# A change to a kernel

A Trainium2 kernel in raw Bass. Each change is traced through the code before it is run; then its result is given, and at the end why.

## The inputs

From the reference program:

~~~python
D_MODEL = 1024
BATCH = 1
SEQ = 256
DEPTH = 2
CTX_LEN = 256
GRID_W = 64
RMS_EPS = 1e-6
L2_EPS = 1e-6
ROPE_THETA = 10000.0
Q_BLOCK = 128
HEAD_DIM = 64
ATTN_SCALE = HEAD_DIM ** -0.5
DIFF_HEADS = 4
DIFF_V_DIM = 2 * HEAD_DIM
GQA_Q_HEADS = 8
GQA_KV_HEADS = 2
GQA_REP = GQA_Q_HEADS // GQA_KV_HEADS
DIFF_QK_W = DIFF_HEADS * 2 * HEAD_DIM
DIFF_V_W = DIFF_HEADS * DIFF_V_DIM
GQA_Q_W = GQA_Q_HEADS * HEAD_DIM
GQA_KV_W = GQA_KV_HEADS * HEAD_DIM
ATTN_SPLIT_IDX = (DIFF_QK_W, 2 * DIFF_QK_W, 2 * DIFF_QK_W + DIFF_V_W,
                  2 * DIFF_QK_W + DIFF_V_W + GQA_Q_W,
                  2 * DIFF_QK_W + DIFF_V_W + GQA_Q_W + GQA_KV_W)
ATTN_IN_W = 2 * DIFF_QK_W + DIFF_V_W + GQA_Q_W + 2 * GQA_KV_W
ATTN_OUT_W = DIFF_V_W + GQA_Q_W
GDN_HEADS = 8
GDN_HEAD_DIM = 128
GDN_W = GDN_HEADS * GDN_HEAD_DIM
GDN_CONV_K = 4
GDN_CONV_LEFT = 2
GDN_CHUNK = 64
GDN_IN_W = 4 * GDN_W + 4 * GDN_HEADS
FFN_HIDDEN = -(-8 * D_MODEL // (3 * 256)) * 256
~~~

The reference program's inputs, by name, type and shape:

~~~text
x: float32 [1, 256, 1024]
c: float32 [1, 1024]
ctx: float32 [1, 256, 1024]
c_ctx: float32 [1024]
ada_w: float32 [2, 1024, 6144]
ada_b: float32 [2, 6144]
norm_g: float32 [2, 4, 1024]
attn_w_in: float32 [1, 1024, 2304]
attn_w_out: float32 [1, 1024, 1024]
diff_lambda: float32 [1, 4, 64]
diff_subln_g: float32 [1, 128]
gqa_qk_g: float32 [1, 2, 64]
gdn_w_in: float32 [1, 1024, 4128]
gdn_conv_w: float32 [1, 4, 3072]
gdn_a_log: float32 [1, 2, 8]
gdn_dt_bias: float32 [1, 2, 8]
gdn_norm_g: float32 [1, 128]
gdn_w_out: float32 [1, 1024, 1024]
ffn_w_gate_up: float32 [2, 1024, 5632]
ffn_w_down: float32 [2, 2816, 1024]
~~~

## The kernel

This version passes the check below. Parts that the changes do not touch are left out, as marked.

~~~python
from contextlib import ExitStack
import numpy as np
import concourse.bass as bass
from concourse import mybir
F32 = mybir.dt.float32
F32R = mybir.dt.float32r
BF16 = mybir.dt.bfloat16
ALU = mybir.AluOpType
ACT = mybir.ActivationFunctionType
AXIS_X = mybir.AxisListType.X
P = 128
D = 1024
KT = D // P
CTX, LAT = 256, 256
T = CTX + LAT
STREAMS = ((0, CTX), (CTX, T))
GRID_W = 64
ROPE_THETA = 10000.0
RMS_EPS = 1e-6
L2_EPS = 1e-6
HEAD = 64
DIFF_HEADS = 4
# ... lines 23 to 27 left out
FFN = 2816
FT = FFN // P
# ... lines 30 to 32 left out
BLOCK = 32
C_IDENT, C_ONES, C_TRIF, C_TRIB = 0, 128, 256, 384
# ... lines 35 to 43 left out
def shape_tables():
# ... lines 45 to 50 left out
    low, high = i[q == 0], i[q == 1]
# ... lines 52 to 55 left out
    rows, cols = (n // GRID_W).astype(np.float32), (n % GRID_W).astype(np.float32)
# ... lines 57 to 71 left out
ADA_TILES = 2
# ... lines 73 to 77 left out
ADA_BATCHES = ((0, 4), (4, 12), (12, 18), (18, 24))
# ... lines 79 to 86 left out
             + [(kind, h) for h in range(GH) for kind in "qz"])
WHOLE_AT = 1 + 2 * GH
# ... lines 89 to 94 stand in the diff
    return [u for u, s in enumerate(QK_TILES) if QKV_STEPS.index(s) == n - (2 if u in NORMED else 1)]
def key_tile(tile):
# ... lines 97 to 127 left out
def ada_turns(n):
    first, last = ada_edges(n)
    before = [ada_batch(n) - 1] if first and ada_batch(n) > 1 else []
    return before, [0] if last and ada_batch(n) == 0 else []
def stream():
    out = [("ada", n) for n in ada_after("start", 0)]
    for n, (kind, t) in enumerate(QKV_STEPS):
# ... lines 135 to 137 left out
    out += [("attout", m) for m in range(KT)] + [("ada", a) for a in gap("gap0")]
    for layer in range(2):
        if layer:
# ... lines 141 to 150 stand in the diff
             gdn_w_out, ffn_w_gate_up, ffn_w_down, tables, out):
    with ExitStack() as stack:
        def sem(name):
            return stack.enter_context(nc.semaphore(name))
        top = [(nc.sbuf_base + 31) // 32 * 32]
        def at(name, shape, dtype, offset):
            return nc.alloc_sbuf_tensor_at(name, [P] + shape, dtype, offset=offset)[:]
# ... lines 158 to 162 left out
        N_RAW, N_SPLIT = 8, 3
        xT = place("xT", [KT, T])
        H_BASE = top[0]
        h_both = place("h_both", [2, KT, T], F32R)
        h_hi, h_lo = h_both[:, 0], h_both[:, 1]
        W_BASE = top[0]
        h_work = at("h_work", [KT, T], F32, H_BASE + KT * T * 4)
        w_raw = [place(f"w_raw{n}", [KT, P]) for n in range(N_RAW)]
        w_lo = [at(f"w_lo{n}", [KT, P], F32R, W_BASE + n * KT * P * 4) for n in range(N_RAW)]
        W_HI_BASE = top[0]
        w_hi = [place(f"w_hi{n}", [KT, P], F32R) for n in range(N_SPLIT)]
        BIG = top[0]
# ... lines 175 to 181 left out
        ada_bias = place("ada_bias", [2 * 6 * KT])
        mods = place("mods", [2, 6, KT, 2])
# ... lines 184 to 189 stand in the diff
        tab = place("tab", [C_N])
        TAIL = top[0] - (C_N - C_KEEP) * 4
# ... lines 192 to 198 left out
        ident, ones = tab[:, C_IDENT:C_IDENT + P], tab[:, C_ONES:C_ONES + P]
# ... lines 200 to 202 left out
        eps, one = tab[:, C_EPS:C_EPS + 1], tab[:, C_ONE:C_ONE + 1]
        tok = at("tok", [4, D], F32, BIG)
# ... lines 205 to 212 stand in the diff
        probs = at("probs", [PROB_RING, 2, T], F32, BIG + 55296)
        probsT = at("probsT", [2, 2, 4, P], F32, BIG + 16384)
        o_sb = at("o_sb", [KT, T], F32, BIG + 71680)
        o_sq = at("o_sq", [T], F32, BIG + 88064)
        qk_n = at("qk_n", [3, T], F32, BIG + 71680)
        qk_sq = at("qk_sq", [2, T], F32, BIG + 77824)
        qk_cosed = at("qk_cosed", [2, LAT], F32, BIG + 81920)
        qk_sined = at("qk_sined", [2, LAT], F32, BIG + 83968)
# ... lines 221 to 227 stand in the diff
        q_fm = at("q_fm", [GH, LAT], F32, BIG + 32768)
        z_fm = at("z_fm", [GH, LAT], F32, BIG + 40960)
        gram = [at(f"gram{d}", [4 * GH, P], F32, BIG + 49152 + 16384 * d) for d in range(2)]
# ... lines 231 to 252 left out
        read_rstd = at("read_rstd", [2, 2 * LAT], F32, BIG + 24576)
        def norm_views(name, offset):
            return (at(name + "_rstd", [T], F32, offset), at(name + "_sq", [4, T], F32, offset + 2048),
# ... lines 256 to 267 stand in the diff
        done_at = {}
        products_done = sem("products_done")
        evacuated = [sem(f"evacuated{n}") for n in range(8)]
        raw_in = [sem(f"raw_in{n}") for n in range(N_RAW)]
        w_hi_ready, w_lo_ready = sem("w_hi_ready"), sem("w_lo_ready")
        tables_in, rows_in, tok_in = sem("tables_in"), sem("rows_in"), sem("tok_in")
        act_chain, dve_chain, pool_chain = sem("act_chain"), sem("dve_chain"), sem("pool_chain")
        silu_ready, ada_cleared = sem("silu_ready"), sem("ada_cleared")
        lam_sums, lam_exps, lam_ready = sem("lam_sums"), sem("lam_exps"), sem("lam_ready")
        rows_ready, mods_ready = sem("rows_ready"), sem("mods_ready")
# ... lines 278 to 280 left out
        y_acc_ready, x_updated = sem("y_acc_ready"), sem("x_updated")
# ... lines 282 to 284 left out
        act_hi_ready, act_lo_ready = sem("act_hi_ready"), sem("act_lo_ready")
# ... lines 286 to 292 left out
        blocks_in, blocks_masked = sem("blocks_in"), sem("blocks_masked")
        steps_done = sem("steps_done")
        key_sums_ready, key_norms, unit_gates = sem("key_sums_ready"), sem("key_norms"), sem("unit_gates")
        diagonals_in, inverse_in, turned_in = sem("diagonals_in"), sem("inverse_in"), sem("turned_in")
        diagonal_ready, turned_ready = sem("diagonal_ready"), sem("turned_ready")
        blocks_scaled = sem("blocks_scaled")
        cleared = sem("cleared")
        q_decayed, decay_masked = sem("q_decayed"), sem("decay_masked")
        v_end_ready, state_decayed = sem("v_end_ready"), sem("state_decayed")
# ... lines 302 to 308 stand in the diff
        where = {key: n for n, key in enumerate(chunks)}
        split_chunks = [key for key in chunks if key[0] != "ada" and key[0] != "gdnout"
                        and not (key[0] == "gdn" and key[1] in "qz")]
        split_no = {key: n for n, key in enumerate(split_chunks)}
        def ahead(key, stop=None):
            last = len(split_chunks) - 1 if stop is None else split_no[stop]
            return min(split_no[key] + 2, last)
# ... lines 316 to 318 left out
        for n, key in enumerate(chunks):
# ... lines 320 to 322 left out
        def wait_raw(eng, key):
            eng.wait_ge(raw_in[where[key] % N_RAW], landed[where[key]])
        def wait_product(eng, job):
            eng.wait_ge(products_done, done_at[job])
        def wait_evacuated(eng, job):
            bank, turn = turn_of[job]
            eng.wait_ge(evacuated[bank], turn)
        def release(ins, job):
            ins.then_inc(evacuated[turn_of[job][0]], 1)
# ... lines 332 to 338 stand in the diff
        def mod_col(layer, part, k, s):
            return mods[:, layer, part, k, s:s + 1]
# ... lines 341 to 356 left out
        CHUNKS = T // CHUNK
        LAT_CHUNK = CTX // CHUNK
        READS = GH // 2
        CONV_LEFT = 2
# ... lines 361 to 411 left out
        def rows(block, count=1):
            return slice(BLOCK * block, BLOCK * (block + count))
# ... lines 414 to 437 left out
        def gdn_tensor(pe, take, finish, project, project_together, project_whole, to_tokens, turn_rows):
# ... lines 439 to 467 left out
            FOUR = [(d, q) for q in range(2) for d in range(2)]
# ... lines 469 to 811 left out
        def gdn_vector(dve, link, split_to, take_mods):
# ... lines 813 to 960 left out
            for job in core_jobs():
                kind = job[0]
                if kind == "T32":
                    half = job[1]
                    for d, q in [(d, q) for q in range(2) for d in range(2)]:
# ... lines 966 to 971 left out
                        if q == d:
# ... lines 973 to 975 left out
                            last = nc.vector.tensor_tensor(
# ... lines 977 to 987 left out
                elif kind == "KQ":
# ... lines 989 to 991 left out
                    for d in range(2):
                        decay = attn_of(c, d, hq)
                        last = nc.vector.tensor_tensor(decay, shaped_as(units(bank(job)), decay), decay, ALU.mult)
                    release(last, job)
                elif kind == "KS":
# ... lines 997 to 999 left out
                    for i in range(4):
                        h = 4 * hq + i
                        last = nc.vector.scalar_tensor_tensor(
# ... lines 1003 to 1005 left out
                elif kind == "S":
# ... lines 1007 to 1011 left out
                    else:
                        dve.wait_ge(state_decayed, decayed_at[s, d, hq])
                        ins = nc.vector.tensor_tensor(state[:, slots, :], units(bank(job)), state[:, slots, :], ALU.add)
                    release(ins, job)
                elif kind == "O":
# ... lines 1017 to 1021 left out
                    else:
                        wait_evacuated(dve, ("O", s - 1, 1 - d, hq))
                        ins = nc.vector.tensor_tensor(dst, dst, units(bank(job)), ALU.add)
# ... lines 1025 to 1111 left out
        def _(pe):
            jobs = [0]
            def finish(ins, job):
                jobs[0] += 1
                done_at[job] = jobs[0]
                ins.then_inc(products_done, 1)
            def take(job, ring="work"):
                b = RINGS[ring][taken[ring] % len(RINGS[ring])]
                taken[ring] += 1
                if used[b]:
                    pe.wait_ge(evacuated[b], used[b])
                used[b] += 1
                turn_of[job] = (b, used[b])
                return banks[b]
# ... lines 1126 to 1133 left out
            def ada(ids):
                for n in ids:
# ... lines 1136 to 1143 left out
                    low, high = ADA_BATCHES[ada_batch(n)]
# ... lines 1145 to 1155 left out
            def three(dst, stationary, moving, kk, first, last, before=None):
                for k in kk:
                    if before:
                        before(k)
                    for a, b in ((0, 0), (0, 1), (1, 0)):
                        m = nc.tensor.matmul(dst, stationary(a, k), moving(b, k),
                                             start=(first and k == kk[0] and a == b == 0),
                                             stop=(last and k == kk[-1] and a == 1))
                return m
            def two(dst, w, both, k, start, stop):
                halves = dst.rearrange("p (b n) -> p b n", b=2)
                if stop:
                    nc.tensor.matmul(dst[:, 0:LAT], w(1, k), both[:, 0], start=False, stop=False)
                    return nc.tensor.matmul(halves, w(0, k), both, start=False, stop=True)
                nc.tensor.matmul(halves, w(0, k), both, start=start, stop=False)
                return nc.tensor.matmul(dst[:, 0:LAT], w(1, k), both[:, 0], start=False, stop=False)
# ... lines 1172 to 1176 left out
            def project_lat_together(keys):
                dsts = [take(key) for key in keys]
                ws = [weights(key) for key in keys]
                for k in range(KT):
                    pe.wait_ge(h_ready, 3 * KT + k + 1)
                    for key, dst, w in zip(keys, dsts, ws):
                        m = two(dst, w, h_both[:, :, k, CTX:T], k, k == 0, k == KT - 1)
# ... lines 1184 to 1194 stand in the diff
                             range(KT), True, True), job)
            def project_together(first_of, lo, keys, widths=(P, P), ring="work"):
                dsts = [take(key, ring)[0:width, lo:T] for key, width in zip(keys, widths)]
# ... lines 1198 to 1213 left out
            def project_gdn_out():
                tiles = 3
                dsts = [take(("y", 2, m))[:, CTX:T] for m in range(tiles)]
# ... lines 1217 to 1248 left out
            def post_norm(i):
                lo = first_out(i)
                pe.wait_ge(y_acc_ready, (i + 1) * KT)
                dst = take(("post", i), "side")
                finish(nc.tensor.matmul(dst[:, lo:T], ones, post_views[i][2][:, lo:T],
                                        start=True, stop=True), ("post", i))
# ... lines 1255 to 1259 left out
            def ffn(layer):
# ... lines 1261 to 1267 left out
                for n in range(1, 2 * FT):
                    if n >= len(together):
                        key = ("gate", layer, n)
                        if layer:
                            project_lat(key)
# ... lines 1273 to 1295 stand in the diff
                dst = take(("x", k))
                for t in range(4):
                    m = nc.tensor.transpose(dst[:, t * P:(t + 1) * P], tok[:, t, k * P:(k + 1) * P], ident)
# ... lines 1299 to 1331 left out
            def scores(n):
# ... lines 1333 to 1335 left out
                dsts = [take(("s", n, m), "att") for m in range(2)]
                for m in range(2):
                    half = slice(m * HEAD, (m + 1) * HEAD)
# ... lines 1339 to 1394 left out
            if LAST_SUB == 3:
                ada(ada_after("gap1", 1))
                pre_norm(2)
                ada(ada_after("gap1", 2))
                gdn_tensor(pe, take, finish, project, project_together, project_whole, to_tokens, turn_rows)
# ... lines 1400 to 1415 stand in the diff
            splits = [0]
            def link(ins):
                chain[0] += 1
                ins.then_inc(act_chain, 1)
                act.wait_ge(act_chain, chain[0])
            def split_to(n):
                while splits[0] <= n:
                    m = splits[0]
                    key = split_chunks[m]
                    if m >= N_SPLIT:
                        wait_product(act, split_job(split_chunks[m - N_SPLIT]))
                    wait_raw(act, key)
                    tiles, w = chunk_shape(key)
                    nc.scalar.activation(w_hi[m % N_SPLIT][:, 0:tiles, 0:w], raw_slot(key)[:, 0:tiles, 0:w],
                                         ACT.Copy).then_inc(w_hi_ready, 1)
                    splits[0] += 1
# ... lines 1432 to 1437 left out
            def pre_norm(i):
# ... lines 1439 to 1451 left out
                for k in range(KT + 1):
                    if k < KT:
                        act.wait_ge(pre_scaled, i * KT + k + 1)
                        for s in range(lo // CTX, 2):
                            a, b = STREAMS[s]
                            last = nc.scalar.activation(h_work[:, k, a:b], h_work[:, k, a:b],
                                                        ACT.Identity, scale=mod_col(layer, part + 1, k, s),
                                                        bias=mod_col(layer, part, k, s))
                        last.then_inc(h32_ready, 1)
                    for m in {0: [0], 1: []}.get(k, [k - 1]):
                        act.wait_ge(h32_ready, i * KT + m + 1)
                        nc.scalar.activation(h_hi[:, m, lo:T], h_work[:, m, lo:T], ACT.Copy).then_inc(h_hi_ready, 1)
                    if k == KT - 3:
                        split_to(ahead(FIRST_CHUNK[i]))
            def take_y(i, m):
                lo = first_out(i)
                wait_product(act, ("y", i, m))
# ... lines 1469 to 1478 stand in the diff
                for s in range(lo // CTX, 2):
# ... lines 1480 to 1489 stand in the diff
            def out_project(i, name):
                for m in range(KT):
                    split_out(split_to, i, m)
                    take_y(i, m)
            def ffn(layer):
                i = 2 * layer + 1
                lo = first_token(i)
                for n in range(2 * FT):
# ... lines 1498 to 1500 left out
                    if layer:
                        wait_product(act, key)
                        if n >= 4 and n % 2 == 0:
                            act.wait_ge(hidden_ready, n // 2 - 1)
                        nc.scalar.activation((a_tmp if n % 2 else s_tmp)[:, j % 2, 0:LAT], bank(key)[:, LAT:2 * LAT],
                                             ACT.Copy).then_inc(half_out, 1)
                        if n % 2:
                            wait_evacuated(act, ("gate", layer, n - 1))
# ... lines 1509 to 1516 stand in the diff
                            wait_evacuated(act, ("gate", layer, n - 3))
                        release(nc.scalar.activation(s_tmp[:, j % 2, lo:T], bank(key)[:, lo:T], ACT.Silu), key)
                    else:
                        wait_evacuated(act, key)
# ... lines 1521 to 1529 stand in the diff
                (rowsA[R_C + 8:R_C + 16, :], c.rearrange("b (k p) -> (b k) p", p=P)),
# ... lines 1531 to 1573 left out
            for n in range(len(ATT_UNITS) + TURN_LAG + 2):
                if n == SPLIT_OUT_AT:
                    split_to(ahead(("attout", 0)))
                if n < len(ATT_UNITS):
                    tile, qb = ATT_UNITS[n]
                    for m in range(2):
# ... lines 1580 to 1583 left out
                        release(nc.scalar.activation(probs[:, n % PROB_RING, m, 0:keys_of(qb)],
                                                     bank(("s", n, m))[:, 0:keys_of(qb)], ACT.Exp,
                                                     bias=stats[:, n % 4, m:m + 1],
                                                     accum_out=stats[:, n % 4, 2 + m:3 + m]), ("s", n, m))
                if TURN_LAG < n <= len(ATT_UNITS) + TURN_LAG and ATT_UNITS[n - TURN_LAG - 1][1] == 3:
                    tile = ATT_UNITS[n - TURN_LAG - 1][0]
                    src = bank(("o", tile))
# ... lines 1591 to 1616 left out
            if LAST_SUB == 3:
                pre_norm(2)
                gdn_scalar(act, link, split_to, rstd, preload_logs)
                out_project(2, "gdnout")
# ... lines 1621 to 1627 stand in the diff
            splits = [0]
            def link(ins):
                chain[0] += 1
                ins.then_inc(dve_chain, 1)
                dve.wait_ge(dve_chain, chain[0])
            def split_to(n):
                while splits[0] <= n:
                    m = splits[0]
                    key = split_chunks[m]
                    tiles, w = chunk_shape(key)
                    dve.wait_ge(w_hi_ready, m + 1)
                    nc.vector.tensor_tensor(w_lo[where[key] % N_RAW][:, 0:tiles, 0:w], raw_slot(key)[:, 0:tiles, 0:w],
                                            w_hi[m % N_SPLIT][:, 0:tiles, 0:w].bitcast(F32),
                                            ALU.subtract).then_inc(w_lo_ready, 1)
                    splits[0] += 1
            def take_mods(batch):
                low, high = ADA_BATCHES[batch]
# ... lines 1645 to 1648 left out
                src = bank(job)[:, 0:2 * tiles * (high - low)].rearrange("p (k g s) -> p g k s", k=tiles, s=2)
                bias = whole(ada_bias, 1).to_broadcast([P, high - low, tiles, 2])
# ... lines 1651 to 1660 left out
            def ada(ids):
                for n in ids:
                    before, after = ada_turns(n)
# ... lines 1664 to 1676 left out
            def pre_norm(i):
# ... lines 1678 to 1680 left out
                for k in range(KT + AHEAD):
                    if k < KT and i:
                        scale_x(i, k)
                    if k >= AHEAD:
# ... lines 1685 to 1688 left out
                        if m == KT - 4:
                            split_to(ahead(FIRST_CHUNK[i]))
# ... lines 1691 to 1703 stand in the diff
                    dve.wait_ge(y_acc_ready, i * KT + m)
                    nc.vector.tensor_tensor(acc, acc, sq, ALU.add).then_inc(y_acc_ready, 1)
            def post_norm(i):
                lo = first_out(i)
                wait_evacuated(dve, ("post", i))
                for k in range(KT + 1):
                    if k < KT:
                        nc.vector.tensor_tensor(y_views[i][:, k, lo:T], y_views[i][:, k, lo:T],
                                                post_views[i][0][:, lo:T], ALU.mult).then_inc(post_scaled, 1)
                    if k:
                        dve.wait_ge(post_scaled, i * KT + k)
                        nc.vector.tensor_tensor(xT[:, k - 1, lo:T], y_views[i][:, k - 1, lo:T], xT[:, k - 1, lo:T],
                                                ALU.add).then_inc(x_updated, 1)
            def ffn(layer):
                i = 2 * layer + 1
                lo = first_token(i)
                for n in range(2 * FT):
# ... lines 1721 to 1723 left out
                    if layer:
# ... lines 1725 to 1727 left out
                        if n % 2:
# ... lines 1729 to 1731 left out
                            dve.wait_ge(silu_out, n // 2 + 1)
                            nc.vector.tensor_tensor(a_tmp[:, j % 2, lo:T], part, s_tmp[:, j % 2, lo:T],
                                                    ALU.mult).then_inc(hidden_ready, 1)
                    elif n % 2:
                        wait_product(dve, key)
                        wait_evacuated(dve, ("gate", layer, n - 1))
                        if n >= 5:
                            dve.wait_ge(act_lo_ready, j - 1)
# ... lines 1740 to 1748 stand in the diff
                wait_product(dve, ("x", k))
                release(nc.vector.tensor_copy(xT[:, k, :], bank(("x", k))), ("x", k))
            for n, (cols, count) in enumerate(((colsA, R_N), (ada_bias, 2 * 6 * KT), (conv_cols, 4 * 3 * GH))):
                wait_product(dve, ("cols", n))
                release(nc.vector.tensor_copy(cols[:, 0:count], bank(("cols", n))[:, 0:count]), ("cols", n))
# ... lines 1754 to 1767 left out
            for n in range(len(QKV_STEPS) + 2):
# ... lines 1769 to 1772 left out
                if 0 < n <= len(QKV_STEPS) and QKV_STEPS[n - 1] in V_TILES:
# ... lines 1774 to 1776 left out
                    src = units(bank(job))
# ... lines 1778 to 1847 left out
            if LAST_SUB == 3:
# ... lines 1849 to 1851 left out
                for m in range(KT):
                    split_out(split_to, 2, m)
                    sum_y(2, m)
# ... lines 1855 to 1866 stand in the diff
            def link(ins):
                chain[0] += 1
                ins.then_inc(pool_chain, 1)
                pool.wait_ge(pool_chain, chain[0])
            def ffn(layer):
                lo = first_token(2 * layer + 1)
                for n in range(2 * FT):
# ... lines 1874 to 1881 stand in the diff
                                        ALU.subtract).then_inc(o_lo_ready, 1)
            for n in range(len(QKV_STEPS) + 2):
                for u in rotate_at(n):
                    if u in NORMED:
                        pool.wait_ge(qk_normed, NORMED.index(u) + 1)
# ... lines 1887 to 1900 left out
                pool.wait_ge(o_hi_ready, tile + 1)
                split_o(tile, o_sb[:, tile, :], 0)
# ... lines 1903 to 1908 stand in the diff
            def columns(w, lo, width=P):
                return w[:, lo:lo + width].rearrange("(k p) m -> p k m", p=P)
            def source(key):
                kind = key[0]
                if kind == "ada":
                    layer, n = divmod(key[1], ADA_GROUPS * ADA_ROUNDS)
                    group, part = divmod(n, ADA_ROUNDS)
                    rows = slice(part * ADA_TILES * P, (part + 1) * ADA_TILES * P)
                    return columns(ada_w[layer][rows, :], group * ADA_WIDTH, ADA_WIDTH)
                if kind == "qkv":
                    col = {"gk": GK_COL, "gv": GV_COL, "dk": DK_COL, "dv": DV_COL, "dq": DQ_COL}
                    return columns(attn_w_in[0], col[key[1]] + key[2] * P)
# ... lines 1921 to 1926 stand in the diff
                if kind == "gdn":
                    col = {"q": 0, "k": GW, "v": 2 * GW, "z": 3 * GW, "ab": 4 * GW}[key[1]]
# ... lines 1929 to 1931 left out
            sp.dma_start(tab, tables).then_inc(tables_in, 16)
            sp.dma_start(tok[:, 0:2, :], ctx[0].rearrange("(t p) d -> p t d", p=P)).then_inc(tok_in, 16)
            sp.dma_start(tok[:, 2:4, :], x[0].rearrange("(t p) d -> p t d", p=P)).then_inc(tok_in, 16)
            for n, key in enumerate(chunks):
# ... lines 1936 to 1945 left out
                slot, done = w_raw[n % N_RAW], raw_in[n % N_RAW]
                if key[:2] == ("qkv", "gq"):
                    for g in range(GQA_KV):
                        col = GQ_COL + g * (GQA_HEADS // GQA_KV) * HEAD + key[2] * HEAD
                        sp.dma_start(slot[:, :, g * HEAD:(g + 1) * HEAD],
                                     columns(attn_w_in[0], col, HEAD)).then_inc(done, 16)
                elif key[0] == "attout":
                    rest = attn_w_out[0][DIFF_HEADS * P:, key[1] * P:(key[1] + 1) * P]
                    sp.dma_start(slot[:, 0:DIFF_HEADS, :],
                                 columns(attn_w_out[0][0:DIFF_HEADS * P, :], key[1] * P)).then_inc(done, 16)
                    for g in range(GQA_KV):
                        src = rest[g * (KT - DIFF_HEADS) * HEAD:(g + 1) * (KT - DIFF_HEADS) * HEAD, :]
                        sp.dma_start(slot[g * HEAD:(g + 1) * HEAD, DIFF_HEADS:KT, :],
# ... lines 1959 to 1975 stand in the diff
SUBLN_AT = [4 * h + 5 + TURN_LAG for h in range(DIFF_HEADS)]
def split_job(key):
    if key[0] in ("ada", "gate", "down", "qkv", "gdn"):
# ... lines 1979 to 1998 left out
~~~

## The check

Each version is built for the chip and then run in the instruction-level simulator with its race detector on. The run must end, and the outputs must be finite and agree with the reference within bounds. A version can fail by a data race, a semaphore race, a deadlock, NaN or inf, wrong values, a read of memory that it has not written, or a refusal by the build. The simulator fills memory that was never written with NaN and refuses most reads of bytes that still belong to an earlier tile.

## Change 1, to the kernel above

~~~diff
--- before.py
+++ after.py
@@ -89,6 +89,9 @@
 CONV_TILES = [s for s in GDN_STEPS if s[0] in "kvq"]
 CONV_CHANNEL = {"q": 0, "k": GH, "v": 2 * GH}
 DOWN_PARTS = ((0, 8), (8, 16), (16, FT))
+LAST_HALVES = [(half, c) for half in range(2) for c in range(FT // 2)]
+TOKENS = [(t, half) for t in range(LAT // P) for half in range(2)]
+TURNED_LATE = [("row", 0), ("row", 1), ("xt",) + TOKENS[0], ("xt",) + TOKENS[1], ("xt",) + TOKENS[2], ("xt",) + TOKENS[3]]
 def stat_at(n):
     return [u for u in NORMED if QKV_STEPS.index(QK_TILES[u]) == n - 1]
 def rotate_at(n):
@@ -141,10 +144,11 @@
             out += [("gdn", kind, t) for kind, t in GDN_STEPS] + [("gdnout", m) for m in range(KT)]
         for n in range(2 * FT):
             out += [("gate", layer, n)] + [("ada", a) for a in ada_after(f"gate{layer}", n)]
-        for m in range(KT):
-            out += [("down", layer, m, part) for part in range(3)]
         if layer == 0:
+            for m in range(KT):
+                out += [("down", layer, m, part) for part in range(3)]
             out += [("ada", a) for a in gap("gap1")]
+    out += [("down", 1, half, c) for half, c in LAST_HALVES]
     return out
 def backbone(nc, x, c, ctx, c_ctx, ada_w, ada_b, norm_g, attn_w_in, attn_w_out, diff_lambda,
              diff_subln_g, gqa_qk_g, gdn_w_in, gdn_conv_w, gdn_a_log, gdn_dt_bias, gdn_norm_g,
@@ -184,6 +188,8 @@
         lam_two = place("lam_two", [5])
         gates = place("gates", [13, 4, 2 * GH])
         stats = place("stats", [4, 6])
+        y_sums = stats[:, 0, 0:4].rearrange("p (h t) -> p h t", h=2)
+        y_rest, y_scale = stats[:, 1, 0:2], stats[:, 1, 2:4]
         sub_gain = place("sub_gain", [1])
         key_sums = place("key_sums", [3, 4, GH])
         block_gates = place("block_gates", [4, BLOCK])
@@ -205,8 +211,14 @@
         rowsA = at("rowsA", [P], F32, BIG + 16384)
         rowsB = at("rowsB", [P], F32, BIG + 16896)
         rowsC = at("rowsC", [P], F32, BIG + 17408)
-        act_both = at("act_both", [2, FT, T], F32R, BIG)
-        act_hi, act_lo = act_both[:, 0], act_both[:, 1]
+        act_hi = at("act_hi", [FT, T], F32R, BIG)
+        act_lo = at("act_lo", [FT, T], F32R, BIG + FT * T * 4)
+        late_hi = at("late_hi", [FT, LAT], F32R, BIG)
+        late_lo = at("late_lo", [FT, LAT], F32R, BIG + FT * LAT * 4)
+        x_tok = at("x_tok", [LAT // P, D], F32, BIG + 45056)
+        gate_row = at("gate_row", [D], F32, BIG + 53248)
+        gate_diag = at("gate_diag", [KT, P], F32, BIG + 57344)
+        y_gated = at("y_gated", [LAT // P, D], F32, BIG + 61440)
         q_sb = at("q_sb", [KT, T], F32, BIG)
         k_sb = at("k_sb", [5, T], F32, BIG + 32768)
         v_sb = at("v_sb", [4, 640], F32, BIG + 43008)
@@ -221,7 +233,6 @@
         v_fm = at("v_fm", [2, T], F32, BIG + 86016)
         s_tmp = at("s_tmp", [2, T], F32, scr)
         a_tmp = at("a_tmp", [2, T], F32, scr + 4096)
-        lat_sums = s_tmp
         k_fm = at("k_fm", [GH, T], F32, BIG)
         v_conv = at("v_conv", [GH, T], F32, BIG + 16384)
         k_tok = at("k_tok", [4, GH, P], F32, BIG + 16384)
@@ -256,12 +267,12 @@
                     at(name + "_acc", [T], F32, offset + 10240))
         pre_rstd, pre_sq, _ = norm_views("pre", BIG + 73728)
         post_views = [norm_views("post0", BIG + 73728), norm_views("post1", H_BASE + 16384),
-                      norm_views("post2", BIG + 73728), norm_views("post3", H_BASE + 16384)]
+                      norm_views("post2", BIG + 73728)]
         y_views = [at("y0", [KT, T], F32, BIG), at("y1", [KT, T], F32, H_BASE),
-                   at("y2", [KT, T], F32, BIG), at("y3", [KT, T], F32, H_BASE)]
-        out_sb = at("out_sb", [2, D], F32, BIG)
+                   at("y2", [KT, T], F32, BIG)]
+        out_sb = at("out_sb", [LAT // P, D], F32, BIG + 81920)
         banks = [stack.enter_context(nc.psum_tensor(f"bank{n}", [P, T], F32))[:] for n in range(8)]
-        RINGS = {"work": (2, 3, 4, 5, 6), "side": (7, 1), "att": (2, 3, 4, 5, 6, 1), "out": (7,), "gdn": (2, 3, 4, 5), "extra": (0, 7, 1, 6), "core": (2, 3, 4, 5, 6, 7, 1, 0)}
+        RINGS = {"work": (2, 3, 4, 5, 6), "side": (7, 1), "att": (2, 3, 4, 5, 6, 1), "out": (7,), "late": (0, 7, 1), "gdn": (2, 3, 4, 5), "extra": (0, 7, 1, 6), "core": (2, 3, 4, 5, 6, 7, 1, 0)}
         taken = {ring: 0 for ring in RINGS}
         used = [0] * 8
         turn_of = {}
@@ -302,7 +313,8 @@
         z_ready, q_squared = sem("z_ready"), sem("q_squared")
         read_sq, o_gated, o_whole_ready = sem("read_sq"), sem("o_gated"), sem("o_whole_ready")
         out_stored = sem("out_stored")
-        half_out, silu_out, hidden_ready, y_taken = sem("half_out"), sem("silu_out"), sem("hidden_ready"), sem("y_taken")
+        half_out, silu_out, hidden_ready = sem("half_out"), sem("silu_out"), sem("hidden_ready")
+        diag_ready, y_squared, y_bias, y_rstd, y_gated_ready, out_ready = sem("diag_ready"), sem("y_squared"), sem("y_bias"), sem("y_rstd"), sem("y_gated"), sem("out_ready")
         chunks = stream()
         if LAST_SUB < 2:
             chunks = [k for k in chunks if k[0] == "ada" or k[0] in ("qkv", "attout") or k[1] == 0]
@@ -332,7 +344,7 @@
         def bank(job):
             return banks[turn_of[job][0]]
         def chunk_shape(key):
-            if key[0] == "down":
+            if key[0] == "down" and key[1] == 0:
                 a, b = DOWN_PARTS[key[3]]
                 return b - a, P
             return KT, 2 * 2 * GH if key[:2] == ("gdn", "ab") else P
@@ -1184,11 +1196,13 @@
                         if k == KT - 1:
                             finish(m, key)
             def weights(key):
+                slot = weight_slots(key)
+                return lambda part, k: slot[part][:, k, :]
+            def weight_slots(key):
                 n = split_no[key]
                 pe.wait_ge(w_hi_ready, n + 1)
                 pe.wait_ge(w_lo_ready, n + 1)
-                slot = (w_hi[n % N_SPLIT], w_lo[where[key] % N_RAW])
-                return lambda part, k: slot[part][:, k, :]
+                return (w_hi[n % N_SPLIT], w_lo[where[key] % N_RAW])
             def project(key, job, lo, ring="work"):
                 w = weights(key)
                 finish(three(take(job, ring)[:, lo:T], w, lambda part, k: (h_hi, h_lo)[part][:, k, lo:T],
@@ -1273,23 +1287,55 @@
                         else:
                             project(key, key, lo)
                     ada(ada_after(f"gate{layer}", n))
+                    if layer and n in LATE_AT:
+                        turn_late(TURNED_LATE[3 + LATE_AT.index(n)])
+                if layer:
+                    down_by_token()
+                    return
                 for m in range(KT):
                     dst = take(("y", i, m))
                     for part, (a, b) in enumerate(DOWN_PARTS):
                         w = weights(("down", layer, m, part))
                         def hidden_there(k):
-                            if m == 0:
-                                pe.wait_ge(act_hi_ready, layer * FT + k + 1)
-                                pe.wait_ge(act_lo_ready, layer * FT + k + 1)
-                        if layer:
-                            for k in range(a, b):
-                                hidden_there(k)
-                                last = two(dst, lambda p, k: w(p, k - a), act_both[:, :, k, CTX:T], k, k == 0, k == FT - 1)
-                        else:
-                            last = three(dst, lambda p, k: w(p, k - a), lambda p, k: (act_hi, act_lo)[p][:, k, :],
-                                         range(a, b), part == 0, part == 2, before=hidden_there)
+                            pe.wait_ge(act_hi_ready, k + 1)
+                            pe.wait_ge(act_lo_ready, k + 1)
+                        last = three(dst, lambda p, k: w(p, k - a), lambda p, k: (act_hi, act_lo)[p][:, k, :],
+                                     range(a, b), part == 0, part == 2, before=hidden_there if m == 0 else None)
                         finish(last, ("down", layer, m, part))
                     done_at[("y", i, m)] = jobs[0]
+            def turn_late(job):
+                dst = take(job, "late")
+                if job[0] == "row":
+                    pe.wait_ge(diag_ready, 1)
+                    m = nc.tensor.matmul(dst, ones, gate_diag[:, 4 * job[1]:4 * job[1] + 4, :], start=True, stop=True)
+                else:
+                    t, half = job[1:]
+                    pe.wait_ge(x_updated, 3 * KT)
+                    for k in range(4):
+                        m = nc.tensor.transpose(dst[:, k * P:(k + 1) * P],
+                                                xT[:, 4 * half + k, CTX + t * P:CTX + (t + 1) * P], ident)
+                finish(m, job)
+            def down_by_token():
+                for half in range(2):
+                    dsts = [take(("z", half, t)) for t in range(LAT // P)]
+                    def add(t, k, w, a, b):
+                        return nc.tensor.matmul(dsts[t], (late_hi, late_lo)[a][:, k, t * P:(t + 1) * P], w[b][:, k % 2, :],
+                                                start=(k == a == b == 0), stop=(k == FT - 1 and a == 1))
+                    for c in range(FT // 2):
+                        key = ("down", 1, half, c)
+                        w = [part.rearrange("p (t a) m -> p t (a m)", t=2) for part in weight_slots(key)]
+                        kk = (2 * c, 2 * c + 1)
+                        if half == 0:
+                            pe.wait_ge(act_hi_ready, FT + kk[1] + 1)
+                            pe.wait_ge(act_lo_ready, FT + kk[1] + 1)
+                        order = [(t, k) for k in kk for t in range(2)] if c < FT // 2 - 1 else [(t, k) for t in range(2) for k in kk]
+                        for t, k in order:
+                            for a, b in ((0, 0), (0, 1), (1, 0)):
+                                m = add(t, k, w, a, b)
+                            if k == FT - 1 and t == 0:
+                                finish(m, ("z", half, 0))
+                        finish(m, key)
+                    done_at[("z", half, 1)] = jobs[0]
             pe.wait_ge(tables_in, 16)
             pe.wait_ge(tok_in, 16 * 2)
             for k in range(KT):
@@ -1400,16 +1446,9 @@
                 project_gdn_out()
                 post_norm(2)
                 pre_norm(3)
+                for job in TURNED_LATE[:3]:
+                    turn_late(job)
                 ffn(1)
-                post_norm(3)
-            for half in range(2):
-                for t in range(LAT // P):
-                    dst = take(("out", t, half))
-                    for k in range(4):
-                        pe.wait_ge(x_updated, LAST_SUB * KT + 4 * half + k + 1)
-                        m = nc.tensor.transpose(dst[:, k * P:(k + 1) * P],
-                                                xT[:, 4 * half + k, CTX + t * P:CTX + (t + 1) * P], ident)
-                    finish(m, ("out", t, half))
         @block.scalar
         def _(act):
             chain = [0]
@@ -1469,10 +1508,6 @@
                 if m >= 2:
                     act.wait_ge(y_acc_ready, i * KT + m - 1)
                 src = bank(("y", i, m))
-                if i == 3:
-                    nc.scalar.activation(lat_sums[:, m % 2, 0:LAT], src[:, LAT:2 * LAT], ACT.Copy).then_inc(half_out, 1)
-                    wait_evacuated(act, ("y", i, m))
-                    src = lat_sums[:, m % 2]
                 if m == 0:
                     act.wait_ge(mods_ready, i // 2 * 4 + (4 if i % 2 else 2))
                 nc.scalar.activation(post_views[i][1][:, m % 2, lo:T], src[:, lo:T], ACT.Square)
@@ -1480,10 +1515,7 @@
                     a, b = STREAMS[s]
                     last = nc.scalar.activation(y_views[i][:, m, a:b], src[:, a:b], ACT.Copy,
                                                 scale=mod_col(i // 2, 3 * (i % 2) + 2, m, s))
-                if i == 3:
-                    last.then_inc(y_taken, 1)
-                else:
-                    release(last, ("y", i, m))
+                release(last, ("y", i, m))
             def post_norm(i):
                 lo = first_out(i)
                 rstd(post_views[i][0][:, lo:T], bank(("post", i))[:, lo:T], ("post", i), 1.0 / D)
@@ -1509,8 +1541,14 @@
                             nc.scalar.activation(s_tmp[:, j % 2, lo:T], s_tmp[:, j % 2, 0:LAT],
                                                  ACT.Silu).then_inc(silu_out, 1)
                             act.wait_ge(hidden_ready, n // 2 + 1)
-                            nc.scalar.activation(act_hi[:, n // 2, lo:T], a_tmp[:, j % 2, lo:T],
+                            nc.scalar.activation(late_hi[:, n // 2, :], a_tmp[:, j % 2, lo:T],
                                                  ACT.Copy).then_inc(act_hi_ready, 1)
+                        if n in COPIED_AT:
+                            job = TURNED_LATE[COPIED_AT.index(n)]
+                            wait_product(act, job)
+                            dst = gate_row if job[0] == "row" else x_tok[:, job[1], :]
+                            half = job[-1]
+                            release(nc.scalar.activation(dst[:, half * 512:(half + 1) * 512], bank(job), ACT.Copy), job)
                     elif n % 2 == 0:
                         wait_product(act, key)
                         if n >= 4:
@@ -1521,9 +1559,28 @@
                         nc.scalar.activation(act_hi[:, n // 2, lo:T], a_tmp[:, j % 2, lo:T],
                                              ACT.Copy).then_inc(act_hi_ready, 1)
                 preload_logs()
+                if layer:
+                    square_by_token()
+                    return
                 for m in range(KT):
                     split_to(ahead(("down", layer, m, 2), LAST_DOWN[layer]))
                     take_y(i, m)
+            def square_by_token():
+                for half, c in LAST_HALVES:
+                    split_to(ahead(("down", 1, half, c)))
+                    if c < FT // 2 - 1:
+                        continue
+                    for t in range(LAT // P):
+                        wait_product(act, ("z", half, t))
+                        nc.scalar.activation(s_tmp[:, t, :], bank(("z", half, t)), ACT.Square,
+                                             accum_out=y_sums[:, half, t:t + 1]).then_inc(y_squared, 1)
+                        if half:
+                            act.wait_ge(y_bias, 1)
+                            act.wait_ge(y_squared, 3 + t)
+                            link(nc.scalar.activation(y_scale[:, t:t + 1], y_sums[:, 1, t:t + 1], ACT.Ln,
+                                                      bias=y_rest[:, t:t + 1], scale=1.0 / D))
+                            nc.scalar.activation(y_scale[:, t:t + 1], y_scale[:, t:t + 1], ACT.Exp,
+                                                 scale=-0.5).then_inc(y_rstd, 1)
             row_dmas = [
                 (rowsA[R_NORM:R_NORM + 64, :], norm_g.rearrange("l n (k p) -> (l n k) p", p=P)),
                 (rowsA[R_C:R_C + 8, :], c_ctx.rearrange("(k p) -> k p", p=P)),
@@ -1621,7 +1678,6 @@
                 post_norm(2)
                 pre_norm(3)
                 ffn(1)
-                post_norm(3)
         @block.vector
         def _(dve):
             chain = [0]
@@ -1691,13 +1747,7 @@
             def sum_y(i, m):
                 lo = first_out(i)
                 acc, sq = post_views[i][2][:, lo:T], post_views[i][1][:, m % 2, lo:T]
-                if i == 3:
-                    dve.wait_ge(half_out, 2 * FT + m + 1)
-                    release(nc.vector.tensor_tensor(lat_sums[:, m % 2, CTX:T], bank(("y", i, m))[:, 0:LAT],
-                                                    lat_sums[:, m % 2, 0:LAT], ALU.add), ("y", i, m))
-                    dve.wait_ge(y_taken, m + 1)
-                else:
-                    wait_evacuated(dve, ("y", i, m))
+                wait_evacuated(dve, ("y", i, m))
                 if m == 0:
                     nc.vector.tensor_copy(acc, sq).then_inc(y_acc_ready, 1)
                 else:
@@ -1740,9 +1790,33 @@
                         release(nc.vector.tensor_tensor(a_tmp[:, j % 2, lo:T], bank(key)[:, lo:T],
                                                         s_tmp[:, j % 2, lo:T], ALU.mult), key)
                     ada(ada_after(f"gate{layer}", n))
+                if layer:
+                    finish_by_token()
+                    return
                 for m in range(KT):
                     split_to(ahead(("down", layer, m, 2), LAST_DOWN[layer]))
                     sum_y(i, m)
+            def finish_by_token():
+                rows = lambda ap, half: ap[:, half * 512:(half + 1) * 512]
+                for half, c in LAST_HALVES:
+                    split_to(ahead(("down", 1, half, c)))
+                    if c < FT // 2 - 1:
+                        continue
+                    wait_evacuated(dve, ("row", half))
+                    for t in range(LAT // P):
+                        dve.wait_ge(y_squared, 2 * half + t + 1)
+                        nc.vector.tensor_tensor(rows(y_gated[:, t], half), bank(("z", half, t)), rows(gate_row, half),
+                                                ALU.mult).then_inc(y_gated_ready, 1)
+                    if half == 0:
+                        nc.vector.tensor_scalar(y_rest, y_sums[:, 0, :], 1.0 / D, RMS_EPS, ALU.mult,
+                                                ALU.add).then_inc(y_bias, 1)
+                dve.wait_ge(y_gated_ready, 4)
+                for t, half in TOKENS:
+                    wait_evacuated(dve, ("xt", t, half))
+                    dve.wait_ge(y_rstd, t + 1)
+                    nc.vector.scalar_tensor_tensor(out=rows(out_sb[:, t], half), in0=rows(y_gated[:, t], half),
+                                                   scalar=y_scale[:, t:t + 1], in1=rows(x_tok[:, t], half),
+                                                   op0=ALU.mult, op1=ALU.add).then_inc(out_ready, 1)
             nc.vector.memset(banks[0], 0.0).then_inc(ada_cleared, 1)
             nc.vector.memset(silu_pad, 0.0).then_inc(ada_cleared, 1)
             for k in range(KT):
@@ -1855,12 +1929,6 @@
                 post_norm(2)
                 pre_norm(3)
                 ffn(1)
-                post_norm(3)
-            for half in range(2):
-                for t in range(LAT // P):
-                    job = ("out", t, half)
-                    wait_product(dve, job)
-                    release(nc.vector.tensor_copy(out_sb[:, t, half * 512:(half + 1) * 512], bank(job)), job)
         @block.gpsimd
         def _(pool):
             chain = [0]
@@ -1874,8 +1942,8 @@
                     if n % 2:
                         j = layer * FT + n // 2
                         pool.wait_ge(act_hi_ready, j + 1)
-                        nc.gpsimd.tensor_tensor(act_lo[:, n // 2, lo:T], a_tmp[:, j % 2, lo:T],
-                                                act_hi[:, n // 2, lo:T].bitcast(F32),
+                        hi, low = (late_hi[:, n // 2, :], late_lo[:, n // 2, :]) if layer else (act_hi[:, n // 2, :], act_lo[:, n // 2, :])
+                        nc.gpsimd.tensor_tensor(low, a_tmp[:, j % 2, lo:T], hi.bitcast(F32),
                                                 ALU.subtract).then_inc(act_lo_ready, 1)
             def split_o(tile, src, lo):
                 nc.gpsimd.tensor_tensor(h_lo[:, tile, lo:T], src, h_hi[:, tile, lo:T].bitcast(F32),
@@ -1903,6 +1971,11 @@
             ffn(0)
             if LAST_SUB == 3:
                 gdn_gpsimd(pool, link)
+                wait_product(pool, ("y", 2, 0))
+                pool.wait_ge(mods_ready, 8)
+                nc.gpsimd.tensor_tensor(gate_diag, ident.unsqueeze(1).to_broadcast([P, KT, P]),
+                                        mods[:, 1, 5, :, 1:2].to_broadcast([P, KT, P]),
+                                        ALU.mult).then_inc(diag_ready, 1)
                 ffn(1)
         @block.sync
         def _(sp):
@@ -1921,6 +1994,8 @@
                 if kind == "gate":
                     j, up = divmod(key[2], 2)
                     return columns(ffn_w_gate_up[key[1]], up * FFN + j * P)
+                if kind == "down" and key[1]:
+                    return columns(ffn_w_down[1][2 * key[3] * P:2 * (key[3] + 1) * P, :], key[2] * 512, 512)
                 if kind == "down":
                     a, b = DOWN_PARTS[key[3]]
                     return columns(ffn_w_down[key[1]][a * P:b * P, :], key[2] * P)
@@ -1959,17 +2034,18 @@
                                      src.rearrange("(r d) m -> d r m", d=HEAD)).then_inc(done, 16)
                 else:
                     src = source(key)
-                    dst = slot.rearrange("p (t a) m -> p t (a m)", t=ADA_TILES) if key[0] == "ada" else slot
+                    dst = slot.rearrange("p (t a) m -> p t (a m)", t=2) if key[0] == "ada" or key[:2] == ("down", 1) else slot
                     sp.dma_start(dst[:, 0:src.shape[1], 0:src.shape[2]], src).then_inc(done, 16)
-            for t in range(LAT // P):
-                for half in range(2):
-                    wait_evacuated(sp, ("out", t, half))
-                sp.dma_start(out[0, t * P:(t + 1) * P, :], out_sb[:, t, :]).then_inc(out_stored, 16)
-            sp.wait_ge(out_stored, 16 * (LAT // P))
+            for n, (t, half) in enumerate(TOKENS):
+                sp.wait_ge(out_ready, n + 1)
+                cols = slice(half * 512, (half + 1) * 512)
+                sp.dma_start(out[0, t * P:(t + 1) * P, cols], out_sb[:, t, cols]).then_inc(out_stored, 16)
+            sp.wait_ge(out_stored, 16 * len(TOKENS))
 ROW_DMAS = 12
 TURNED_SLOT, Z64_SLOT, Q_DEC_SLOT, Z_SLOT = 0, 2, 5, 7
 LAST_SUB = 3
 AHEAD = 3
+LATE_AT, COPIED_AT = (10, 12, 14), (4, 5, 6, 12, 14, 16)
 LAST_QKV = ("qkv",) + QKV_STEPS[-1]
 SPLIT_OUT_AT = len(ATT_UNITS)
 TURN_LAG, PROB_RING = 3, 4
~~~

### Trace

1. Hunks in order.
- Constants: `LAST_HALVES` (22 pairs), `TOKENS`, `TURNED_LATE` (6 jobs).
- `stream()`: layer 1 gets 22 `("down",1,half,c)` chunks instead of 24.
- `y_sums`, `y_rest`, `y_scale`: views of `stats`.
- `late_hi`, `late_lo`, `x_tok`, `gate_row`, `gate_diag`, `y_gated` and a moved `out_sb`, all in BIG.
- `lat_sums`, `post3`, `y3` removed; ring `late` = (0, 7, 1); six semaphores added, `y_taken` removed.
- `chunk_shape`: layer-1 down falls to `KT, P`; `weight_slots` is split from `weights`.
- PE: `turn_late`, `down_by_token`; the final transposes go.
- ACT: copies at `COPIED_AT`, `square_by_token`. DVE: `finish_by_token`. Pool: `gate_diag`, `late_lo`.
- SP: new source and slot view, four output DMAs.

2. Space relative to BIG.
- `late_hi` 0..22528, `late_lo` 22528..45056, `x_tok` 45056..53248.
- `gate_row` 53248..57344, `gate_diag` 57344..61440, `y_gated` 61440..69632, `out_sb` 81920..90112.

None overlap. The old `act_both` was 2·22·512·4 = 90112 bytes, so `out_sb` ends where it ended, and `scr` (`s_tmp`, `a_tmp`) coexisted with it.

3. Is a weight chunk laid out as it is read? `columns(ffn_w_down[1][2c·P : 2(c+1)·P], half*512, 512)` is [P, 2, 512], and the slot is viewed as [P, 2, 512] by `"p (t a) m -> p t (a m)"`. The split covers all 1024 elements. PE reads `w[b][:, k % 2, :]` with k = 2c, 2c+1, hence rows k·P onward. For c = 0, 5, 10, kk is (0,1), (10,11), (20,21). The layout agrees.

4. Accumulation. `start=(k == a == b == 0)` holds once per (half, t), on the first matmul into each of two separate banks. `stop` is at k = 21, a = 1. Each output has 512 fp32 columns, one bank, and the Trainium skill's PSUM page says a `first_mm` clears only that bank. The three products hi·hi, hi·lo, lo·hi give [tokens, features], with `late` stationary and 128 columns wide. At c = 10 the order is t-major, so `("z",half,0)` finishes on t = 0, k = 21, and `finish(m, key)` covers t = 1; `done_at[("z",half,1)]` takes that count.

5. Hidden data. For half 0 the waits are FT + kk[1] + 1 = 24 at c = 0, 34 at c = 5, 44 at c = 10, on both ready semaphores. Layer 0 leaves each at 22 and layer 1 ends at 44. Half 1 follows in PE order. ACT writes 256 columns to `late_hi[:, n//2, :]`; Pool waits `act_hi_ready` j+1 before `late_lo`.

6. Does the split pipeline stall? At chunk n both engines split to n+2; ACT then waits for the product of n-1, and `finish(m, key)` posts every chunk. At half 0, c = 10, chunks half 1 c = 0, 1 are already split before the z waits, and up to those chunks PE needs nothing from those z readers. `split_job` names "down" in its first branch; its return is left out, but layer 0 finishes under the same style of key. `LAST_DOWN[1]` is no longer looked up by the printed lines.

7. Late bank turns. The first three jobs take banks 0, 7, 1; jobs 3..5 take 0, 7, 1 again at n = 10, 12, 14. ACT releases the first three at n = 4, 5, 6 and copies the others at 12, 14, 16, after PE has issued them. `take` waits on `used[b]`, shared with the side and core rings, so an earlier user of those banks must release first. No cycle.

8. Can `diag_ready` deadlock? PE waits on it before `ffn(1)`; Pool needs `("y",2,0)` and `mods_ready` 8. If the last modulation batch came during gate 1, PE would be waiting on itself. Batch (18, 24) contains layer 1 parts 3 to 5, since a group is 512 columns, and `pre_norm(3)` needs parts 3 and 4 before gate 1. `take_mods` is also passed into `gdn_vector`. Its increments are left out; the printed waits 2, 4, 6, 8 fit four per layer. The cycle does not form on what is printed.

9. Is the memory under `gate_diag` free? `gram[0]` spans 49152..65536. Pool writes after `("y",2,0)`, whose input is the gated output of the core; uses of `gram` are upstream. Other GDN buffers there are on left-out lines. `y2` at 0..16384 is finished by DVE before its `hidden_ready`, which ACT awaits before `late_hi`.

10. Values of the gate row. `gate_diag[q,k,m] = ident[q,m]·gate[q,k]`; ones transposed times it yields gate[m,k] in every partition, at column k·128+m. Index [1, 5, :, 1] is the latent gate formerly used by `take_y` for i = 3. The moving operand is [P,4,128] against a [P,512] destination: equal counts, 512 each. Fp32 `ones` and `gate_diag` agree in dtype. SBUF operands are legal for Pool, and ACT copies PSUM to SBUF.

11. `x_tok`: PE waits `x_updated` 24 = three sublayers, so xT is final, since the fourth update is removed. The residual is added in `finish_by_token`.

12. Statistics. `y_squared` goes 1, 2 in half 0 and 3, 4 in half 1. DVE waits for 1, 2 before reading the same z bank, then forms `y_rest = sum0/D + eps`. So ACT and DVE never read that bank together, which the PSUM page forbids. In half 1 ACT waits `y_bias` 1 and `y_squared` 3+t, then Ln(sum1/D + rest), `link`, Exp with -0.5: the rsqrt. The same-engine reads are waited for.

13. Does the second Square overwrite `s_tmp[:, t, :]` unordered? PE's last half-1 chunk needs a DVE split issued after DVE waited `y_squared` 2, and ACT awaits that product: ordered. Gate readers of `s_tmp` precede `hidden_ready`, which ACT waited for.

14. z banks are never released, but four z jobs occupy four of five work banks with no later taker. Gate users release them beforehand.

15. Output. DVE waits `y_gated_ready` 4, the evacuation of each `xt`, and `y_rstd` t+1. `out_ready` 1..4 follows TOKENS, matching the SP loop; the final wait is 64 = 4·16. `out_sb` overlaps `pre_sq` and `post2`, whose readers finished before gate 1. The semaphore string "y_gated" equals a tensor's name; these are different kinds of object. Keys "row", "xt", "z" do not appear among other printed jobs.

16. Weighing. No printed line gives a certain failure. The residual risk is in left-out lines: the mods counts, GDN buffers and job names. The riskiest new access is Pool's `gate_diag` write over `gram`, closed by `wait_product(pool, ("y", 2, 0))`. The forecast is a pass.

Verdict before the run: it passes the check (chance of passing: 77 in 100).

### Result

The version passed the check. It also gave the right result on a Trainium2 chip.

## Why change 1 passed

A near version failed with a data race:

~~~text
PsumBankConflict: PSUM bank conflict (core 0): Activation READ(bank6) and the earlier DVE READ(bank6) both use PSUM bank 6, partitions 0-31, and nothing orders them: the earlier instruction is DVE instruction #956 and engine Activation is only synchronized with DVE instructions through #953.
Prior Instruction I-11314 : DVE TensorTensor wait:S[products_done]>=652 out=[dt.float32@y_gated_98_set:[[2048, 128], [1, 512]]] in=[dt.float32@bank6_set:[[512, 128], [1, 512]], dt.float32@gate_row_96_set:[[1024, 128], [1, 512]]] op=AluOpType.mult  update:S[y_gated]++1
[cut]
~~~

From that version to this one:

~~~diff
--- before.py
+++ after.py
@@ -1805,9 +1805,8 @@
                     wait_evacuated(dve, ("row", half))
                     for t in range(LAT // P):
-                        wait_product(dve, ("z", half, t))
+                        dve.wait_ge(y_squared, 2 * half + t + 1)
                         nc.vector.tensor_tensor(rows(y_gated[:, t], half), bank(("z", half, t)), rows(gate_row, half),
                                                 ALU.mult).then_inc(y_gated_ready, 1)
                     if half == 0:
-                        dve.wait_ge(y_squared, 2)
                         nc.vector.tensor_scalar(y_rest, y_sums[:, 0, :], 1.0 / D, RMS_EPS, ALU.mult,
                                                 ALU.add).then_inc(y_bias, 1)
~~~

Where it could most easily have broken: each z bank has two readers on two engines. ACT runs the `ACT.Square` over `bank(("z", half, t))`; DVE multiplies the same bank by `gate_row`. Both depend on the same PE product, which does not order them against each other.

`dve.wait_ge(y_squared, 2 * half + t + 1)` keeps it right. The Square itself increments `y_squared`, in the order (half, t), so the wait values 1, 2, 3, 4 each mean that the Square of that same bank has completed. The increment follows `wait_product`, so the product wait is implied. ACT's next Square uses another bank.

The near version had `wait_product(dve, ("z", half, t))` there, and waited for `y_squared` 2 only after both half-0 multiplies. Its message names a DVE TensorTensor multiply into `y_gated`, waiting only on `products_done`, against an Activation read of bank6 with nothing ordering them. The Activation instruction is not printed; it is likely the Square.

The deciding rule is on the Trainium skill's PSUM page and in the message: two engines may not access one bank and quadrant at once, and read against read counts. The page measured ScalarE and VectorE reads colliding on the chip. The near version on a chip: not run.

The trace in hindsight. Step 12 decided it: it counted `y_squared` 1, 2 and 3, 4 and saw that DVE waits for the Square of the same bank, which is the order that the near version lacked. Step 16 ranked Pool's `gate_diag` write as the riskiest access; the near run points to the bank read of step 12 instead.

Steps 6 (the return of `split_job`), 8 (the `mods_ready` increments) and 9 (other GDN buffers) rested on left-out lines. The simulator pass shows no stall or race from them in the simulator; the separate chip run gave the right result.

To carry over. When a change makes two engines read the same PSUM bank and quadrant after one matmul, check that one reader is ordered after the other's completion, since a shared wait on the product does not order two reads and read against read collides.
